# Two layers: differential attention with convolution, RWKV recurrence, gated FFNs

A Trainium2 kernel in Tile, and a series of changes to it. Each change is traced through the code, then its result is given.

The kernel runs a differential-attention and convolution mixer, a gated FFN, an RWKV mixer and a second FFN over 1024 tokens of width 1024, with most large matmuls done as three products of high and low halves. Working tiles come from rotating pools: 40 `u` slots, 6 `w`, 2 `raw`, and in PSUM 2 `A` tiles and 4 one-bank `B` tiles. In `rwkv`, eight units (four time quarters by two head groups) pass through the generators `prepare1` and `prepare2`, the function `chunks` and the generator `finish`, which `pump` interleaves. `finish` stores each unit in a DRAM tile `YS[q][g]`; `rwkv` loads these tiles back, and `out_proj` multiplies them by the output weights and hands each token tile to the layer-norm tail. Ordering comes from the dependencies that the scheduler derives from code order and from slots given at first write.

## The inputs

The reference program's inputs, by name, type and shape:

~~~text
x: float32 [1, 1024, 1024]
ev_w_in: float32 [1, 1024, 3072]
ev_conv_w: float32 [1, 3, 512]
ev_lam_q1: float32 [1, 64]
ev_lam_k1: float32 [1, 64]
ev_lam_q2: float32 [1, 64]
ev_lam_k2: float32 [1, 64]
ev_subln_g: float32 [1, 128]
ev_w_out: float32 [1, 1024, 1024]
rw_mix: float32 [1, 6, 1024]
rw_w_r: float32 [1, 1024, 1024]
rw_w_k: float32 [1, 1024, 1024]
rw_w_v: float32 [1, 1024, 1024]
rw_w_o: float32 [1, 1024, 1024]
rw_w0: float32 [1, 1024]
rw_w1: float32 [1, 1024, 64]
rw_w2: float32 [1, 64, 1024]
rw_a0: float32 [1, 1024]
rw_a1: float32 [1, 1024, 64]
rw_a2: float32 [1, 64, 1024]
rw_g1: float32 [1, 1024, 160]
rw_g2: float32 [1, 160, 1024]
rw_k_k: float32 [1, 1024]
rw_k_a: float32 [1, 1024]
rw_r_k: float32 [1, 16, 64]
rw_gn_g: float32 [1, 1024]
rw_gn_b: float32 [1, 1024]
rw_v0: float32 [0, 1024]
rw_v1: float32 [0, 1024, 32]
rw_v2: float32 [0, 32, 1024]
ffn_w_up: float32 [2, 1024, 5632]
ffn_conv_w: float32 [2, 3, 5632]
ffn_conv_b: float32 [2, 5632]
ffn_w_down: float32 [2, 2816, 1024]
ln1_g: float32 [2, 1024]
ln1_b: float32 [2, 1024]
ln2_g: float32 [2, 1024]
ln2_b: float32 [2, 1024]
~~~

## The kernel

This version passes the check below. Parts that the changes do not touch are left out, as marked.

~~~python
import itertools
import math
from contextlib import ExitStack
import numpy as np
import concourse.bass as bass
import concourse.tile as tile
from concourse import mybir
from concourse._compat import with_exitstack
F32 = mybir.dt.float32
F32R = mybir.dt.float32r
AF = mybir.ActivationFunctionType
ALU = mybir.AluOpType
AX = mybir.AxisListType
P = 128
T = 1024
D = 1024
KT = D // P
FF = 2816
NC = FF // P
ALPHA = 4.0 ** 0.25
LN_EPS = 1e-5
GN_EPS = 64e-5
SUB_EPS = 1e-5
LAM_INIT = 0.8 - 0.6 * math.exp(-0.0)
DECAY_C = math.exp(-0.5)
NEG = -1.0e30
AHEAD = 1500
_cols = {}
_n = 0
for _name, _w in (
    ("conv", 12), ("subg", 1),
    ("f0w", 132), ("f0b", 44), ("f1w", 132), ("f1b", 44),
    ("mix", 48), ("w0", 8), ("a0", 8), ("kk", 8), ("ka", 8), ("rk", 8), ("gng", 8), ("gnb", 8),
    ("l0g", 8), ("l0b", 8), ("l1g", 8), ("l1b", 8), ("l2g", 8), ("l2b", 8),
):
    _cols[_name] = (_n, _w)
    _n += _w
NPAR = _n
class Kern:
    def __init__(self, ctx, tc, ins, out):
# ... lines 41 to 44 left out
        self.pu = ctx.enter_context(tc.tile_pool(name="pu", bufs=40))
        self.pw = ctx.enter_context(tc.tile_pool(name="pw", bufs=6))
        self.pr = ctx.enter_context(tc.tile_pool(name="pr", bufs=2))
        self.ph = ctx.enter_context(tc.tile_pool(name="ph", bufs=2))
        self.ps = ctx.enter_context(tc.tile_pool(name="ps", bufs=4))
        self.pc = ctx.enter_context(tc.tile_pool(name="pc", bufs=1))
        self.pA = ctx.enter_context(tc.tile_pool(name="pA", bufs=2, space=bass.MemoryType.PSUM))
        self.pB = ctx.enter_context(tc.tile_pool(name="pB", bufs=4, space=bass.MemoryType.PSUM))
        self.pd = ctx.enter_context(tc.tile_pool(name="pd", bufs=1, space=bass.MemoryType.DRAM))
        self.par = self.pc.tile([P, NPAR], F32, name="par")
        nc.sync.dma_start(self.par, ins["par"])
        self.ident = self.pc.tile([P, P], F32, name="ident")
        nc.sync.dma_start(self.ident, ins["ident"])
        self.mhalf = self.pc.tile([P, 16], F32, name="mhalf")
        nc.vector.memset(self.mhalf, -0.5)
    def nm(self, s):
        self.uid += 1
        return f"{s}_{self.uid}"
    def U(self, s="u", dt=F32, shape=(P, 1024)):
        return self.pu.tile(list(shape), dt, tag="u", name=self.nm(s))
    def W(self, s="w", dt=F32R):
        return self.pw.tile([P, 1024], dt, tag="w", name=self.nm(s))
    def RAW(self, s="raw"):
        return self.pr.tile([P, 1024], F32, tag="raw", name=self.nm(s))
    def H(self, s="h"):
        return self.ph.tile([P, 512], F32, tag="h", name=self.nm(s))
    def S(self, w, s="s", tag=None, bufs=None):
        kw = {"bufs": bufs} if bufs else {}
        return self.ps.tile([P, w], F32, tag=tag or f"s{w}", name=self.nm(s), **kw)
    def A(self, s="psA"):
        return self.pA.tile([P, 1024], F32, tag="A", name=self.nm(s))
    def B(self, s="psB"):
        return self.pB.tile([P, 512], F32, tag="B", name=self.nm(s))
    def pc_(self, name, i=0):
        o, w = _cols[name]
        return self.par[:, o + i:o + i + 1]
    def split(self, raw, hi, lo):
        self.nc.scalar.copy(hi, raw)
        self.nc.vector.tensor_sub(lo, raw, hi.bitcast(F32))
    def load_split(self, src, alloc, s="w"):
        raw = self.RAW()
        self.nc.sync.dma_start(raw, src)
        hi, lo = alloc(s + "h", F32R), alloc(s + "l", F32R)
        self.split(raw, hi, lo)
        return hi, lo
    def mm3(self, ps, ah, al, bh, bl, first, last):
        nc = self.nc
        nc.tensor.matmul(ps, ah, bh, start=first, stop=False)
        nc.tensor.matmul(ps, ah, bl, start=False, stop=False)
        nc.tensor.matmul(ps, al, bh, start=False, stop=last)
    def split_half(self, src, s="x"):
        t = self.U(s, F32R)
        self.nc.scalar.copy(t[:, :512], src)
        self.nc.vector.tensor_sub(t[:, 512:], src, t[:, :512].bitcast(F32))
        return t
    def col_tile(self, ps, wh, wl, xs, h):
        for kt in range(KT):
            ks = slice(kt * P, kt * P + P)
            x = xs[h][kt]
            self.mm3(ps, wh[:, ks], wl[:, ks], x[:, :512], x[:, 512:], kt == 0, kt == KT - 1)
    def ln_stats(self, r):
        nc = self.nc
        st = self.S(12, "bst")
        for j in range(2):
            nc.vector.bn_stats(st[:, j * 6:j * 6 + 6], r[:, j * 512:j * 512 + 512])
        mv = self.S(2, "mv")
        nc.vector.bn_aggr(mv, st)
        rs = self.S(1, "rstd")
        nc.gpsimd.tensor_scalar(rs, mv[:, 1:2], 1.0, LN_EPS, ALU.mult, ALU.add)
        nc.gpsimd.tensor_tensor(rs, rs, self.mhalf[:, 0:1], op=ALU.pow)
        return mv, rs
    def ln_norm(self, r):
        mv, rs = self.ln_stats(r)
        self.nc.vector.tensor_scalar(r, r, mv[:, 0:1], rs, ALU.subtract, ALU.mult)
        return r
    def bc_row(self, src_row, scale=None):
        t = self.U("bc")
        self.nc.sync.dma_start(t, src_row.broadcast_to([P, D]))
        if scale is not None:
            self.nc.gpsimd.tensor_scalar(t, t, scale, 0.0, ALU.mult, ALU.add)
        return t
    def ln_affine(self, dst, z, gbc, bbc, eng):
        eng.tensor_tensor(dst, z, gbc, op=ALU.mult)
        eng.tensor_tensor(dst, dst, bbc, op=ALU.add)
    def to_channels(self, zs, half, gname, bname, xs=None, xf=None):
        nc = self.nc
        hs = slice(half * 512, half * 512 + 512)
        for kt in range(KT):
            ps = self.B("tp")
            for j in range(4):
                nc.tensor.transpose(ps[:, j * P:j * P + P], zs[j][:, kt * P:kt * P + P], self.ident)
            dst = xf[kt][:, hs] if xf is not None else self.H("xfull")
            nc.scalar.activation(dst, ps, AF.Identity, bias=self.pc_(bname, kt), scale=self.pc_(gname, kt))
            if xs is not None:
                x = self.U("x", F32R)
                nc.vector.tensor_copy(x[:, :512], dst)
                nc.vector.tensor_sub(x[:, 512:], dst, x[:, :512].bitcast(F32))
                xs[half].append(x)
    def ffn(self, l, xs, acc, tail):
        nc = self.nc
        wup, wdn = self.ins["wup"], self.ins["wdn"]
        groups = [list(range(2 * i, 2 * i + 2)) for i in range(9)] + [[18, 19, 20, 21]]
        bname, wname = f"f{l}b", f"f{l}w"
        for gi, grp in enumerate(groups):
            gt, wd = [], []
            for c in grp:
                wd.append(self.load_split(wdn[l, c], self.U, "wd"))
                cv = []
                for part in range(2):
                    ct = part * NC + c
                    wh, wl = self.load_split(wup[l, ct], self.W, "wu")
                    ps = self.A("up")
                    for h in range(2):
                        self.col_tile(ps[:, h * 512:h * 512 + 512], wh, wl, xs, h)
                    cc = self.U("cv")
                    nc.scalar.activation(cc, ps, AF.Identity, bias=self.pc_(bname, ct), scale=self.pc_(wname, 88 + ct))
                    nc.vector.scalar_tensor_tensor(cc[:, 1:], ps[:, :T - 1], self.pc_(wname, 44 + ct), cc[:, 1:], ALU.mult, ALU.add)
                    nc.vector.scalar_tensor_tensor(cc[:, 2:], ps[:, :T - 2], self.pc_(wname, ct), cc[:, 2:], ALU.mult, ALU.add)
                    if part == 0:
                        nc.scalar.activation(cc, cc, AF.Silu)
                    cv.append(cc)
                nc.vector.tensor_mul(cv[1], cv[0], cv[1])
                gh, gl = self.U("gh", F32R), self.U("gl", F32R)
                self.split(cv[1], gh, gl)
                gt.append((gh, gl))
            last = gi == len(groups) - 1
            n = len(grp)
            for t in range(8):
                tsl = slice(t * P, t * P + P)
                for dh in range(2):
                    ds_ = slice(dh * 512, dh * 512 + 512)
                    ps = self.B("dn")
                    for i in range(n):
                        self.mm3(ps, gt[i][0][:, tsl], gt[i][1][:, tsl], wd[i][0][:, ds_], wd[i][1][:, ds_], i == 0, i == n - 1)
                    nc.vector.tensor_add(acc[t][:, ds_], acc[t][:, ds_], ps)
                if last:
                    tail(t, acc[t])
    def make_tail(self, gi, bi, row, mode):
        nc = self.nc
        res = {"acc": [], "z": []}
        if mode == "out":
            res["g"], res["b"] = self.bc_row(row[0]), self.bc_row(row[1])
        else:
            res["g"], res["b"] = self.bc_row(row[0], ALPHA), self.bc_row(row[1], ALPHA)
        def tail(t, r):
            z = self.ln_norm(r)
            if mode == "out":
                o = self.U("o")
                self.ln_affine(o, z, res["g"], res["b"], nc.vector if t >= 5 else nc.gpsimd)
                nc.sync.dma_start(self.out[t * P:t * P + P, :], o)
                return
            if t == 0:
                if mode == "hl":
                    res["xs"] = [[], []]
                else:
                    res["xf"] = [self.U("xf") for _ in range(KT)]
            res["z"].append(z)
            an = self.U("acc")
            self.ln_affine(an, z, res["g"], res["b"], nc.gpsimd)
            if mode == "f32":
                nc.sync.dma_start(res["spill"][t], an)
            else:
                res["acc"].append(an)
            if t % 4 == 3:
                zs = res["z"][t - 3:t + 1]
                self.to_channels(zs, t // 4, gi, bi, res.get("xs"), res.get("xf"))
        return tail, res
    def out_proj(self, w, yhl, resid, tail):
        nc = self.nc
        ws = [self.load_split(w[kt], self.W if kt < 3 else self.U, "wo") for kt in range(KT)]
        for t in range(8):
            r = self.U("res")
            nc.sync.dma_start(r, resid[t])
            for dh in range(2):
                ds_ = slice(dh * 512, dh * 512 + 512)
                ps = self.B("op")
                for kt in range(KT):
                    yh, yl = yhl(kt, t)
                    self.mm3(ps, yh, yl, ws[kt][0][:, ds_], ws[kt][1][:, ds_], kt == 0, kt == KT - 1)
                tail(t, r, dh, ps)
    def mixer0(self):
        nc, ins = self.nc, self.ins
        xs = [[], []]
        for kt in range(KT):
            raw = self.RAW()
            nc.sync.dma_start(raw, ins["xT"][kt])
            for h in range(2):
                xs[h].append(self.split_half(raw[:, h * 512:h * 512 + 512]))
        cosT = self.U("cos")
        sinT = self.U("sin")
        mneg = self.pc.tile([P, P], F32, tag="sq", name="mneg")
        ones = self.pc.tile([P, 1], F32, name="ones")
        nc.sync.dma_start(cosT, ins["cosT"])
        nc.sync.dma_start(sinT, ins["sinT"])
        nc.sync.dma_start(mneg, ins["mneg"])
        nc.vector.memset(ones, 1.0)
        subg = self.pc.tile([P, 1], F32, name="subg")
        nc.gpsimd.tensor_scalar(subg, self.pc_("subg"), 1.0 - LAM_INIT, 0.0, ALU.mult, ALU.add)
        lamt = self.H("lam")
        lamv = lamt[:, 0:256].rearrange("p (a b) -> p a b", b=64)
        nc.sync.dma_start(lamv, ins["lam"].broadcast_to([P, 4, 64]))
        lam = self.pc.tile([P, 4], F32, name="lam")
        lp = lamt[:, 256:384].rearrange("p (a b) -> p a b", b=64)
        nc.vector.tensor_mul(lp[:, 0, :], lamv[:, 0, :], lamv[:, 1, :])
        nc.vector.tensor_mul(lp[:, 1, :], lamv[:, 2, :], lamv[:, 3, :])
# ... lines 250 to 257 left out
        def proj_half(w, h):
            ps = self.B("pj")
            self.col_tile(ps, w[0], w[1], xs, h)
            return ps
        def qk_unit(hd, which):
            w = self.load_split(win[12 + which * 4 + hd], self.W, "wq")
            f, rot = self.U("qf"), self.U("qr")
            for h in range(2):
                ps = proj_half(w, h)
                nc.scalar.activation(f[:, h * 512:h * 512 + 512], ps, AF.Copy, scale=0.125 if which == 0 else 1.0)
                yield
            for b in range(2):
# ... lines 270 to 273 left out
            nc.vector.tensor_add(f, f, rot)
            hi, lo = self.U("qh", F32R), self.U("ql", F32R)
            self.split(f, hi, lo)
            qk[hd, which] = (hi, lo)
            yield
        def v_unit(hd):
            w = self.load_split(win[20 + hd], self.W, "wv")
            f = self.U("vf")
            for h in range(2):
                ps = proj_half(w, h)
                nc.scalar.copy(f[:, h * 512:h * 512 + 512], ps)
                yield
            hi, lo = self.U("vh", F32R), self.U("vl", F32R)
            for h in range(2):
                ps = self.B("vt")
# ... lines 289 to 291 left out
                hs = slice(h * 512, h * 512 + 512)
                nc.scalar.copy(hi[:, hs], ps)
                nc.vector.tensor_sub(lo[:, hs], ps, hi[:, hs].bitcast(F32))
            vt[hd] = (hi, lo)
            yield
        def conv_unit(ct):
            w = self.load_split(win[4 + ct], self.W, "wc")
            c = self.U("cc")
            for h in range(2):
                ps = proj_half(w, h)
                nc.scalar.copy(c[:, h * 512:h * 512 + 512], ps)
                yield
            w = self.load_split(win[8 + ct], self.W, "wc")
            u = self.U("cu")
            for h in range(2):
# ... lines 307 to 312 left out
            nc.vector.scalar_tensor_tensor(c[:, 2:], u[:, :T - 2], self.pc_("conv", ct), c[:, 2:], ALU.mult, ALU.add)
            w = self.load_split(win[ct], self.W, "wc")
            for h in range(2):
                ps = proj_half(w, h)
# ... lines 317 to 320 left out
        def softmax_tile(hd, i, ats, sub):
            L = (i + 1) * P
# ... lines 323 to 326 left out
            for m in range(2):
# ... lines 328 to 330 left out
                for c0 in range(0, L, 512):
                    cs = slice(c0, min(c0 + 512, L))
                    self.mm3(ps[:, cs], qh[ms, qs], ql[ms, qs], kh[ms, cs], kl[ms, cs], True, True)
                nc.vector.tensor_add(ps[:, i * P:L], ps[:, i * P:L], mneg)
                mx = self.S(1, "mx")
                nc.vector.tensor_reduce(mx, ps[:, :L], axis=AX.X, op=ALU.max, negate=True)
                p = self.U("p")
                nc.scalar.activation(p[:, :L], ps[:, :L], AF.Exp, bias=mx, accum_out=zz[:, m:m + 1])
# ... lines 339 to 354 left out
        def attention(hd, pump):
            ot = self.U("ot")
            yb[hd] = ot
            for qp in range(4):
# ... lines 359 to 366 left out
                for j in range(nj):
                    o = 0 if j < nj - 1 else P
                    js = slice(j * P, j * P + P)
                    g, b = j // 4, (j % 4) * 256
# ... lines 371 to 375 left out
            for t in range(8):
                nc.tensor.matmul(ps[:, t:t + 1], sq[:, t * P:t * P + P], ones, start=True, stop=True)
            rs = self.S(8, "rs")
            nc.vector.tensor_scalar(rs, ps[:, :8], 1.0 / P, SUB_EPS, ALU.mult, ALU.add)
# ... lines 380 to 384 left out
                    nc.tensor.transpose(ps[:, j * P:j * P + P], rs[:, t:t + 1].broadcast_to([P, P]), self.ident)
                hs = slice(h * 512, h * 512 + 512)
                nc.vector.scalar_tensor_tensor(ot[:, hs], ot[:, hs], subg, ps, ALU.mult, ALU.mult)
        def seq(*gens):
            for g in gens:
                yield from g
        def run_all(g):
            for _ in g:
                pass
        run_all(seq(qk_unit(0, 0), qk_unit(0, 1), v_unit(0)))
        for hd in range(4):
            if hd < 3:
                fill = seq(qk_unit(hd + 1, 0), qk_unit(hd + 1, 1), v_unit(hd + 1), conv_unit(hd))
            else:
                fill = seq(conv_unit(3))
            attention(hd, lambda: (next(fill, None), next(fill, None)))
            run_all(fill)
        return self.token_operand(ya + yb)
    def token_operand(self, fs):
        ys = [[self.split_half(f[:, h * 512:h * 512 + 512], "y") for f in fs] for h in range(2)]
        def get(kt, t):
            y, o = ys[t // 4][kt], (t % 4) * P
            return y[:, o:o + P], y[:, 512 + o:512 + o + P]
        return get
    def rwkv(self, xf):
        nc, ins = self.nc, self.ins
        pc, pd = self.pc, self.pd
        par = self.par
        mixo = _cols["mix"][0]
        der = pc.tile([P, 80], F32, name="der")
        nc.vector.tensor_scalar(der[:, 0:48], par[:, mixo:mixo + 48], -1.0, 1.0, ALU.mult, ALU.add)
        for i, n in enumerate(("w0", "a0", "ka")):
            o = _cols[n][0]
            nc.vector.tensor_scalar(der[:, 48 + 8 * i:56 + 8 * i], par[:, o:o + 8], 0.5, 0.0, ALU.mult, ALU.add)
        nc.vector.tensor_scalar(der[:, 72:80], der[:, 64:72], -1.0, 1.0, ALU.mult, ALU.add)
        onem = lambda i: der[:, i:i + 1]
        hw0, ha0, hka, omk = (lambda c: der[:, 48 + c:49 + c]), (lambda c: der[:, 56 + c:57 + c]), (lambda c: der[:, 64 + c:65 + c]), (lambda c: der[:, 72 + c:73 + c])
        ind = pc.tile([P, 2], F32, name="ind")
        nc.sync.dma_start(ind, ins["ind"])
        blk = pc.tile([P, P], F32, tag="sq", name="blk")
        nc.sync.dma_start(blk, ins["blk"])
        msk = pc.tile([P, P], F32, name="msk")
        nc.sync.dma_start(msk, ins["msk"])
        gc = pc.tile([P, 2, 2, 2, 16], F32, name="gc")
        gateS = [pd.tile([4, P, T], F32, name=f"gateS{i}") for i in range(2)]
        rTS = [pd.tile([P, T], F32, name=f"rTS{i}") for i in range(8)]
        boS = [pd.tile([P, T], F32, name=f"boS{i}") for i in range(8)]
        xfS = [pd.tile([P, T], F32, name=f"xfS{i}") for i in range(8)]
        for kt in range(KT):
            nc.sync.dma_start(xfS[kt], xf[kt])
        bvS = [pd.tile([4, P, T], F32, name=f"bvS{i}") for i in range(2)]
        vS = [pd.tile([8, P, 512], F32, name=f"vS{i}") for i in range(2)]
        kS = [[pd.tile([4, P, 2, 512], F32, name=f"kS{q}_{i}") for i in range(2)] for q in range(4)]
        def variant(i, kt, x=None, h=None, eng=None):
            xm = self.U("xm")
            x = xf[kt] if x is None else x
            o, n = (0, T) if h is None else (h * 512, 512)
            nc.scalar.activation(xm[:, :n], x[:, o:o + n], AF.Identity, scale=onem(i * 8 + kt))
            f = 0 if o else 1
            (eng or nc.vector).scalar_tensor_tensor(xm[:, f:n], x[:, o + f - 1:o + n - 1], self.pc_("mix", i * 8 + kt), xm[:, f:n], ALU.mult, ALU.add)
            return xm
        def ahead(items, make, n=2):
            made = []
            for j in range(len(items) + n):
                if j < len(items):
                    made.append(make(items[j]))
                if j >= n:
                    yield items[j - n], made[j - n]
        def split2(src):
            t = self.U("xv", F32R)
            nc.vector.tensor_copy(t[:, :512], src)
            nc.vector.tensor_sub(t[:, 512:], src, t[:, :512].bitcast(F32))
            return t
        def spread(i, src=None):
            xs = [[], []]
            def make(kt):
                x = None
                if src is not None:
                    x = self.U("xf")
                    nc.sync.dma_start(x, src[kt])
                return variant(i, kt, x)
            for kt, xm in ahead(range(KT), make):
                for h in range(2):
                    xs[h].append(split2(xm[:, h * 512:h * 512 + 512]))
                yield
            return xs
        def lora1(steps):
            lws, pss = {}, {}
            for i, js in steps:
                for j in js:
                    lws[j] = self.W("lw", F32)
                    nc.sync.dma_start(lws[j], ins["lo1"][j])
                    pss[j] = [self.B("lo") for _ in range(2)]
            yield
            for kt, xms in ahead(range(KT), lambda kt: [variant(i, kt) for i, _ in steps]):
                for (i, js), xm in zip(steps, xms):
                    for j in js:
                        for h in range(2):
                            nc.tensor.matmul(pss[j][h], lws[j][:, kt * P:kt * P + P], xm[:, h * 512:h * 512 + 512], start=kt == 0, stop=kt == KT - 1)
                yield
            return pss
# ... lines 486 to 488 left out
        def loras():
            pss = yield from lora1([(5, (2, 3))])
            gf, gf2, tmp = self.U("gf"), self.U("gf2"), self.U("gtmp", F32R)
            for j, g in ((2, gf), (3, gf2)):
                for h in range(2):
                    nc.scalar.activation(g[:, h * 512:h * 512 + 512], pss[j][h], AF.Tanh, scale=0.5)
                nc.vector.tensor_scalar(g, g, 0.5, 0.5, ALU.mult, ALU.add)
            self.split(gf, gah, gal)
            nc.vector.tensor_copy(tmp, gf2)
            nc.vector.tensor_copy(gst, gf2)
# ... lines 499 to 509 left out
        def project(xs, w, evac):
            for ct in range(8):
                wh, wl = self.load_split(w[ct], self.W, "wp")
                ps = self.A("pr")
                for h in range(2):
                    self.col_tile(ps[:, h * 512:h * 512 + 512], wh, wl, xs, h)
                    if h == 0:
                        yield
                evac(ct, ps)
                yield
        def drain(gen, n=1000):
            for _ in range(n):
                try:
                    next(gen)
                except StopIteration as e:
                    return e.value
        def r_evac(ct, ps):
            f = self.U("rT")
            nc.scalar.copy(f, ps)
            nc.sync.dma_start(rTS[ct], f)
# ... lines 530 to 558 left out
        def lora2_w(j, lo_first):
            raw = self.RAW()
            nc.sync.dma_start(raw, ins["lo2"][j])
            st, tmp = self.U("l2s", F32R), self.U("l2t", F32R)
            hi, lo = (slice(64, 128), slice(0, 64)) if lo_first else (slice(0, 64), slice(64, 128))
            nc.scalar.copy(tmp, raw)
            nc.scalar.copy(st[hi, :], raw[hi, :])
            nc.vector.tensor_sub(st[lo, :], raw[lo, :], tmp[lo, :].bitcast(F32))
            return st
# ... lines 568 to 575 left out
        half = lambda h: slice(h * 64, h * 64 + 64)
        def lora2(st, rows, hi, cs):
            pss = []
            for h in range(2):
                hs = slice(h * 512, h * 512 + 512)
                ps = self.B("l2")
                nc.tensor.matmul(ps, st[:, cs], hi[:, hs], start=True, stop=False)
                nc.tensor.matmul(ps, st[rows, cs], hid[rows, hs], start=False, stop=True)
                pss.append(ps)
            return pss
# ... lines 586 to 650 left out
        def k_step(ct, psk):
            if ct == 7:
                xv.append(drain(spread(3, xfS)))
            if parts:
                drain(parts[-1])
            parts.append(k_evac(ct, psk))
            drain(parts[-1], 1)
# ... lines 658 to 680 left out
        ST = pc.tile([P, 2, 256], F32, name="ST")
        nc.gpsimd.memset(ST, 0.0)
        YS = [[pd.tile([P, 1024], F32, name=f"YS{q}_{i}") for i in range(2)] for q in range(4)]
        mbc = [msk[:, j * 64:j * 64 + 64].rearrange("p (o b t) -> p o b t", o=1, b=1).broadcast_to([P, 2, 2, 64]) for j in range(2)]
        Z = [self.W("z", F32) for _ in range(2)]
        for z in Z:
            nc.gpsimd.memset(z, 0.0)
        def prepare1(q, g, u):
            XS, AR, BKT = [], [], []
            tD = pd.tile([2, 32, 32, 32], F32, name=self.nm("tD"))
# ... lines 691 to 724 left out
            G = self.U("G")
# ... lines 726 to 729 left out
            R = self.W("R", F32)
# ... lines 731 to 745 left out
            tT = pd.tile([2, 32, 16, 2, 32], F32, name=self.nm("tT"))
            tU = pd.tile([32, 32, 32], F32, name=self.nm("tU"))
# ... lines 748 to 752 left out
        def prepare2(q, g, u):
            XS, tT, tU = u["XS"], u["tT"], u["tU"]
            TT = self.U("TT")
# ... lines 756 to 783 left out
            XV = []
            RB = self.U("rb")
# ... lines 786 to 797 left out
        def chunks(work, pump):
            ps_ = self.A("sq")
            po_ = self.B("po")
            at = []
            for w, (i, c) in enumerate(work):
                (q, g), u = units[i], U_[i]
                if c == 0:
                    u["O"] = self.U("O")
                    for s in range(2):
                        nc.scalar.copy(u["XV"][s][half(s), 0:256], ST[half(s), g, :])
                at.append((q, g, u, c, ps_[:, w * 512:w * 512 + 512], po_[:, w * 256:w * 256 + 256]))
            xss = []
            with hot():
                for q, g, u, c, ps, po in at:
                    for n, s, F, o, _ in heads:
                        nc.tensor.matmul(ps[F, n * 64:n * 64 + 64], u["XS"][s][:, o + c * 64:o + c * 64 + 64], u["XV"][s][:, c * 256 + n * 64:c * 256 + n * 64 + 64], start=True, stop=True)
                    xs = self.S(256, "xs")
                    nc.scalar.copy(xs, ps[:, 0:256])
                    xss.append(xs)
            for w, (q, g, u, c, ps, po) in enumerate(at):
                for n, s, F, _, _ in heads:
                    nc.tensor.matmul(po[F, n * 64:n * 64 + 64], u["RB"][F, n * 256 + c * 64:n * 256 + c * 64 + 64], u["XV"][s][F, c * 256 + n * 64:c * 256 + n * 64 + 64], start=w == 0 and n == 0, stop=False)
            pump()
            with hot():
                for (q, g, u, c, ps, po), xs in zip(at, xss):
                    for n, s, F, o, _ in heads:
                        nc.tensor.matmul(ps[F, 256 + n * 64:320 + n * 64], u["TT"][F, o + c * 64:o + c * 64 + 64], xs[F, n * 64:n * 64 + 64], start=True, stop=True)
                    for s in range(2):
                        nc.scalar.copy(u["XV"][s][half(s), c * 256:c * 256 + 256], ps[half(s), 256:512])
            pump()
            with hot():
                for q, g, u, c, ps, po in at:
                    if q == 3 and c == 3:
                        continue
                    for n, s, F, _, o in heads:
                        nc.tensor.matmul(ps[F, n * 64:n * 64 + 64], u["BKT"][s][:, o + c * P:o + c * P + 64], u["XV"][s][:, c * 256 + n * 64:c * 256 + n * 64 + 64], start=True, stop=True)
                    sm = self.S(256, "sm")
                    nc.vector.tensor_add(sm, ps[:, 0:256], ST[:, g, :])
                    gv = lambda F: gc[F, g, :, :, 4 * q + c:4 * q + c + 1].rearrange("p a h o -> p (a h) o").broadcast_to([F.stop - F.start, 4, 64])
                    v4 = lambda ap: ap.rearrange("p (n v) -> p n v", v=64)
                    if c < 3:
                        for s in range(2):
                            F = half(s)
                            nc.vector.tensor_tensor(v4(u["XV"][s][F, c * 256 + 256:c * 256 + 512]), v4(sm[F, :]), gv(F), op=ALU.mult)
                    eng = nc.gpsimd if c < 3 else nc.vector
                    eng.tensor_tensor(v4(ST[:, g, :]), v4(sm), gv(slice(0, P)), op=ALU.mult)
            pump()
            for w, (q, g, u, c, ps, po) in enumerate(at):
                for n, s, F, o, _ in heads:
                    nc.tensor.matmul(po[F, n * 64:n * 64 + 64], u["AR"][s][:, o + c * 64:o + c * 64 + 64], u["XV"][s][:, c * 256 + n * 64:c * 256 + n * 64 + 64], start=False, stop=w == len(at) - 1 and n == 3)
            for q, g, u, c, ps, po in at:
                nc.scalar.copy(u["O"][:, c * 256:c * 256 + 256], po)
            pump()
        def finish(q, g, O):
            bv, gt = self.RAW("bv"), self.RAW("gt")
            for t, src in ((bv, bvS), (gt, gateS)):
                nc.sync.dma_start(t.rearrange("p (i t) -> p i t", i=4), src[g][:, :, q * 256:q * 256 + 256].rearrange("i p t -> p i t"))
            Ov = O.rearrange("p (h v) -> p h v", v=64)
            mu = self.S(16, "gmu")
            nc.vector.tensor_reduce(mu, Ov, axis=AX.X, op=ALU.add)
            nc.vector.tensor_scalar(mu, mu, 1.0 / 64, None, ALU.mult)
            bc = lambda t: t.rearrange("p (h o) -> p h o", o=1).broadcast_to([P, 16, 64])
            nc.gpsimd.tensor_tensor(Ov, Ov, bc(mu), op=ALU.subtract)
            yield
            Y = self.W("Y", F32)
            nc.scalar.activation(Y, O, AF.Square)
            vr = self.S(16, "gvr")
            nc.vector.tensor_reduce(vr, Y.rearrange("p (h v) -> p h v", v=64), axis=AX.X, op=ALU.add)
            nc.vector.tensor_scalar(vr, vr, 1.0 / 64, GN_EPS, ALU.mult, ALU.add)
            nc.gpsimd.tensor_tensor(vr, vr, self.mhalf, op=ALU.pow)
            nc.gpsimd.tensor_tensor(Ov, Ov, bc(vr), op=ALU.mult)
            yield
            for i in range(2):
                pt = self.B("yt")
                for c in range(4):
                    nc.tensor.transpose(pt[:, c * P:c * P + P], O[:, c * 256 + i * P:c * 256 + i * P + P], self.ident)
                for s in range(2):
                    pr = 2 * s + i
                    kt = 4 * g + pr
                    nc.scalar.activation(Y[:, pr * 256:pr * 256 + 256].rearrange("p (c t) -> p c t", t=64), pt.rearrange("p (c s t) -> p c s t", s=2, t=64)[:, :, s, :],
                                         AF.Identity, scale=self.pc_("gng", kt), bias=self.pc_("gnb", kt))
                yield
            nc.gpsimd.tensor_tensor(Y, Y, bv, op=ALU.add)
            nc.gpsimd.tensor_tensor(Y, Y, gt, op=ALU.mult)
            nc.sync.dma_start(YS[q][g], Y)
            yield
        units = [(q, g) for q in range(4) for g in range(2)]
        n_u = len(units)
        U_ = [{} for _ in range(n_u)]
        none = iter(())
        p1 = lambda i: prepare1(*units[i], U_[i]) if i < n_u else none
        p2 = lambda i: prepare2(*units[i], U_[i]) if i < n_u else none
        def chain(*gens):
            for gen in gens:
                yield from gen
        second = p2(0)
        pre = chain(p1(0), itertools.islice(second, 3), p1(1), second)
        vgen = project(xv[0], ins["wv"], v_evac)
        for ct in range(8):
            drain(vgen, 1)
            drain(pre, 2)
            drain(vgen, 1)
            drain(pre, 1)
        drain(vgen)
        drain(pre)
        tail = none
        for i in range(n_u + 1):
            g1, g2, tl = p1(i + 2), p2(i + 1), tail
            count = [0]
            def pump():
                p = count[0]
                count[0] += 1
                if p in (0, 4, 5, 6):
                    drain(g2, 1)
                drain(g1, 1)
                if p in (0, 2, 4, 5, 7):
                    drain(tl, 1)
            for h in range(2):
                chunks(([(i - 1, 2 + h)] if i else []) + ([(i, h)] if i < n_u else []), pump)
            drain(tl)
            drain(g2)
            drain(g1)
            tail = finish(*units[i - 1], U_[i - 1]["O"]) if i else none
        drain(tail)
        hl = [[self.load_split(YS[q][g], self.U, "yh") for g in range(2)] for q in range(4)]
        def get(kt, t):
            h, l = hl[t // 2][kt // 4]
            o = (kt % 4) * 256 + (t % 2) * P
            return h[:, o:o + P], l[:, o:o + P]
        return get
def build(tc, ins, out, stop=None):
    with ExitStack() as ctx:
        k = Kern(ctx, tc, ins, out)
        nc = k.nc
        def res_tail(alpha, tail):
            def f(t, r, dh, ps):
                ds_ = slice(dh * 512, dh * 512 + 512)
                nc.vector.scalar_tensor_tensor(r[:, ds_], r[:, ds_], alpha, ps, ALU.mult, ALU.add)
                if dh == 1:
                    tail(t, r)
            return f
        y0 = k.mixer0()
        tail, r0 = k.make_tail("l0g", "l0b", (ins["lng"][0:1, :], ins["lnb"][0:1, :]), "hl")
        x = ins["x"]
        k.out_proj(ins["wout"], y0, [x[t * P:t * P + P, :] for t in range(8)], res_tail(ALPHA, tail))
        if stop == "m0":
            for t in range(8):
                nc.sync.dma_start(out[t * P:t * P + P, :], r0["acc"][t])
            return
        if stop == "f0":
            tail, r1 = k.make_tail("l1g", "l1b", (ins["lng"][1:2, :], ins["lnb"][1:2, :]), "out")
            k.ffn(0, r0["xs"], r0["acc"], tail)
            return
        tail, r1 = k.make_tail("l1g", "l1b", (ins["lng"][1:2, :], ins["lnb"][1:2, :]), "f32")
        r1["spill"] = [k.pd.tile([P, D], F32, name=f"resS{t}") for t in range(8)]
        k.ffn(0, r0["xs"], r0["acc"], tail)
        y1 = k.rwkv(r1["xf"])
        tail, r2 = k.make_tail("l2g", "l2b", (ins["lng"][2:3, :], ins["lnb"][2:3, :]), "hl")
        k.out_proj(ins["wo"], y1, r1["spill"], res_tail(1.0, tail))
        if stop == "m1":
            for t in range(8):
                nc.sync.dma_start(out[t * P:t * P + P, :], r2["acc"][t])
            return
        tail, _ = k.make_tail(None, None, (ins["lng"][3:4, :], ins["lnb"][3:4, :]), "out")
        k.ffn(1, r2["xs"], r2["acc"], tail)
def pack(inputs):
    f = {n: np.asarray(v) for n, v in inputs.items()}
    o = {}
    x = f["x"][0]
    o["x"] = np.ascontiguousarray(x)
    o["xT"] = np.ascontiguousarray(x.T).reshape(KT, P, T)
    def cols(w):
        n = w.shape[1] // P
        return np.ascontiguousarray(w.reshape(KT, P, n, P).transpose(2, 1, 0, 3)).reshape(n, P, KT * P)
    o["win"] = cols(f["ev_w_in"][0])
    o["wout"] = np.ascontiguousarray(f["ev_w_out"][0]).reshape(KT, P, D)
    o["wup"] = np.stack([cols(f["ffn_w_up"][l]) for l in range(2)])
    o["wdn"] = np.ascontiguousarray(f["ffn_w_down"]).reshape(2, NC, P, D)
    for n, s in (("wr", "rw_w_r"), ("wk", "rw_w_k"), ("wv", "rw_w_v")):
        o[n] = cols(f[s][0])
    o["wo"] = np.ascontiguousarray(f["rw_w_o"][0]).reshape(KT, P, D)
    def lo1(w, reps):
        w = np.concatenate([w] * reps, axis=1)
        w = np.concatenate([w, w[:, :P - w.shape[1]]], axis=1) if w.shape[1] < P else w
        return np.ascontiguousarray(w.reshape(KT, P, P).transpose(1, 0, 2)).reshape(P, KT * P)
    g1, g2 = f["rw_g1"][0], f["rw_g2"][0]
    o["lo1"] = np.stack([lo1(f["rw_w1"][0], 2), lo1(f["rw_a1"][0], 2), lo1(g1[:, :P], 1), lo1(g1[:, P:], 4)])
# ... lines 985 to 987 left out
    def put(name, a):
        a = np.asarray(a).reshape(-1, P).T
        c, w = _cols[name]
        assert a.shape[1] == w, (name, a.shape)
        par[:, c:c + w] = a
# ... lines 993 to 998 left out
    for n, s in (("w0", "rw_w0"), ("a0", "rw_a0"), ("kk", "rw_k_k"), ("ka", "rw_k_a"), ("rk", "rw_r_k"),
                 ("gng", "rw_gn_g"), ("gnb", "rw_gn_b")):
        put(n, f[s][0])
    lng = np.stack([f["ln1_g"][0], f["ln2_g"][0], f["ln1_g"][1], f["ln2_g"][1]])
    lnb = np.stack([f["ln1_b"][0], f["ln2_b"][0], f["ln1_b"][1], f["ln2_b"][1]])
    o["lng"], o["lnb"] = lng, lnb
    for i in range(3):
        put(f"l{i}g", lng[i])
        put(f"l{i}b", lnb[i])
    o["par"] = par
    o["lam"] = np.stack([f["ev_lam_q1"][0], f["ev_lam_k1"][0], f["ev_lam_q2"][0], f["ev_lam_k2"][0]])[None]
    o["ident"] = np.eye(P, dtype=np.float32)
    pw = (10000.0 ** (np.arange(0, 64, 2) / 64.0)).astype(np.float32)
    inv = np.float32(1.0) / pw
    ang = (np.arange(T, dtype=np.float32)[:, None] * inv[None, :]).astype(np.float64)
    c, s = np.cos(ang).astype(np.float32).T, np.sin(ang).astype(np.float32).T
    o["cosT"] = np.ascontiguousarray(np.concatenate([c, c, c, c]))
    o["sinT"] = np.ascontiguousarray(np.concatenate([-s, s, -s, s]))
    i = np.arange(P)
    o["mneg"] = np.where(i[None, :] <= i[:, None], 0.0, NEG).astype(np.float32)
    o["ind"] = (i[:, None] // 64 == np.arange(2)[None, :]).astype(np.float32)
    o["blk"] = (i[:, None] // 64 == i[None, :] // 64).astype(np.float32)
    s_, t_ = i[:, None] % 64, i[None, :] % 64
    o["msk"] = np.where(i[None, :] < 64, s_ < t_, s_ <= t_).astype(np.float32)
    o["cmask"] = (np.arange(T)[None, :] % 64 != 0).astype(np.float32)
    return {n: np.ascontiguousarray(v) for n, v in o.items()}
def kernel(**inputs):
    import concourse.bacc as bacc
    from concourse.bass_utils import run_bass_kernel_spmd
    arrays = pack(inputs)
    nc = bacc.Bacc("TRN2", target_bir_lowering=False, num_devices=1)
    ins = {n: nc.dram_tensor(n, a.shape, mybir.dt.from_np(a.dtype), kind="ExternalInput").ap() for n, a in arrays.items()}
    out = nc.dram_tensor("out", (T, D), F32, kind="ExternalOutput").ap()
    with tile.TileContext(nc, schedule_with_timeline_sim=True) as tc:
        build(tc, ins, out)
    r = run_bass_kernel_spmd(nc, [arrays], core_ids=[0])
    return r.results[0]["out"].reshape(1, T, D)
~~~

## The check

Each version is built for the chip and then run in the instruction-level simulator with its race detector on. The run must end, and the outputs must be finite and agree with the reference within bounds. A version can fail by a data race (a PSUM bank conflict among them), a semaphore race, a deadlock, NaN or inf, wrong values, a read of memory that it has not written, or a refusal by the build. The simulator fills memory that was never written with NaN and refuses most reads of bytes that still belong to an earlier tile. Tile gives a tile its slot at its first write; tiles of one tag take their slots in the order in which the code first writes them, while other ready work may be reordered; a deadlock over slots is found when the kernel is built.

## Change 1, to the kernel above

~~~diff
--- before.py
+++ after.py
@@ -209,9 +209,10 @@
                 zs = res["z"][t - 3:t + 1]
                 self.to_channels(zs, t // 4, gi, bi, res.get("xs"), res.get("xf"))
         return tail, res
-    def out_proj(self, w, yhl, resid, tail):
+    def out_proj(self, w, yhl, resid, tail, in_w=3):
         nc = self.nc
-        ws = [self.load_split(w[kt], self.W if kt < 3 else self.U, "wo") for kt in range(KT)]
+        ws = [self.load_split(w[kt], self.W if kt < in_w else self.U, "wo") for kt in range(KT)]
+        yield
         for t in range(8):
             r = self.U("res")
             nc.sync.dma_start(r, resid[t])
@@ -221,7 +222,10 @@
                 for kt in range(KT):
                     yh, yl = yhl(kt, t)
                     self.mm3(ps, yh, yl, ws[kt][0][:, ds_], ws[kt][1][:, ds_], kt == 0, kt == KT - 1)
-                tail(t, r, dh, ps)
+                    if kt % 4 == 3:
+                        if kt == KT - 1:
+                            tail(t, r, dh, ps)
+                        yield
     def mixer0(self):
         nc, ins = self.nc, self.ins
         xs = [[], []]
@@ -406,7 +410,7 @@
             y, o = ys[t // 4][kt], (t % 4) * P
             return y[:, o:o + P], y[:, 512 + o:512 + o + P]
         return get
-    def rwkv(self, xf):
+    def rwkv(self, xf, then):
         nc, ins = self.nc, self.ins
         pc, pd = self.pc, self.pd
         par = self.par
@@ -900,7 +904,22 @@
             drain(pre, 1)
         drain(vgen)
         drain(pre)
+        hl = {}
+        def get(kt, t):
+            q, g = t // 2, kt // 4
+            if (q, g) not in hl:
+                hi, lo = self.U("yh", F32R), self.U("yl", F32R)
+                raw = lo.bitcast(F32)
+                nc.sync.dma_start(raw, YS[q][g])
+                self.split(raw, hi, lo)
+                hl[q, g] = hi, lo
+            h, l = hl[q, g]
+            o = (kt % 4) * 256 + (t % 2) * P
+            return h[:, o:o + P], l[:, o:o + P]
+        after = then(get)
         tail = none
+        steps = {(7, p): 1 for p in range(6, 10)}
+        steps.update({(8, p): 2 for p in range(10)})
         for i in range(n_u + 1):
             g1, g2, tl = p1(i + 2), p2(i + 1), tail
             count = [0]
@@ -912,19 +931,20 @@
                 drain(g1, 1)
                 if p in (0, 2, 4, 5, 7):
                     drain(tl, 1)
+                drain(after, steps.get((i, p), 0))
             for h in range(2):
                 chunks(([(i - 1, 2 + h)] if i else []) + ([(i, h)] if i < n_u else []), pump)
+                if i == n_u - 1 and h == 0:
+                    drain(after, 1)
             drain(tl)
             drain(g2)
             drain(g1)
             tail = finish(*units[i - 1], U_[i - 1]["O"]) if i else none
+        for _ in range(5):
+            drain(tail, 1)
+            drain(after, 1)
         drain(tail)
-        hl = [[self.load_split(YS[q][g], self.U, "yh") for g in range(2)] for q in range(4)]
-        def get(kt, t):
-            h, l = hl[t // 2][kt // 4]
-            o = (kt % 4) * 256 + (t % 2) * P
-            return h[:, o:o + P], l[:, o:o + P]
-        return get
+        drain(after)
 def build(tc, ins, out, stop=None):
     with ExitStack() as ctx:
         k = Kern(ctx, tc, ins, out)
@@ -939,7 +959,8 @@
         y0 = k.mixer0()
         tail, r0 = k.make_tail("l0g", "l0b", (ins["lng"][0:1, :], ins["lnb"][0:1, :]), "hl")
         x = ins["x"]
-        k.out_proj(ins["wout"], y0, [x[t * P:t * P + P, :] for t in range(8)], res_tail(ALPHA, tail))
+        for _ in k.out_proj(ins["wout"], y0, [x[t * P:t * P + P, :] for t in range(8)], res_tail(ALPHA, tail)):
+            pass
         if stop == "m0":
             for t in range(8):
                 nc.sync.dma_start(out[t * P:t * P + P, :], r0["acc"][t])
@@ -951,9 +972,12 @@
         tail, r1 = k.make_tail("l1g", "l1b", (ins["lng"][1:2, :], ins["lnb"][1:2, :]), "f32")
         r1["spill"] = [k.pd.tile([P, D], F32, name=f"resS{t}") for t in range(8)]
         k.ffn(0, r0["xs"], r0["acc"], tail)
-        y1 = k.rwkv(r1["xf"])
-        tail, r2 = k.make_tail("l2g", "l2b", (ins["lng"][2:3, :], ins["lnb"][2:3, :]), "hl")
-        k.out_proj(ins["wo"], y1, r1["spill"], res_tail(1.0, tail))
+        r2 = {}
+        def mix_out(get):
+            tail, res = k.make_tail("l2g", "l2b", (ins["lng"][2:3, :], ins["lnb"][2:3, :]), "hl")
+            yield from k.out_proj(ins["wo"], get, r1["spill"], res_tail(1.0, tail), in_w=0)
+            r2.update(res)
+        k.rwkv(r1["xf"], mix_out)
         if stop == "m1":
             for t in range(8):
                 nc.sync.dma_start(out[t * P:t * P + P, :], r2["acc"][t])
~~~

The change makes `out_proj` a generator stepped inside the `rwkv` unit loop, with all `ws` tiles in `U` and `YS` loaded on demand through `lo`. Two things are to be checked: whether each `YS[q][g]` is written by `finish` before `get` first loads it, and whether the `u` and `B` slots taken by `out_proj` leave the remaining `chunks` and `finish` work able to proceed.

`finish` yields five times and issues `nc.sync.dma_start(YS[q][g], Y)` before the fifth; pumps 0, 2, 4, 5 and 7 step it. Units 0 to 5 are stored by pump 7 of `i == 7`, unit 6 by pump 7 of `i == 8`, unit 7 in the fifth closing pass. `out_proj` yields once after `ws`, then four times per `t`: steps 1 to 3 fall in `i == 7`, 4 to 19 in `i == 8`, 20 to 24 in the closing loop. Step 26 opens `t == 6` in the final `drain(after)`, so every load follows its store.

After step 1 `chunks` and `finish` write no new `u` tile, and `po`, `op`, `yt` fill three of four `B` slots. The weights' `raw` tiles wait for `bv` and `gt` of unit 5, whose `yt` tiles come before the first `op`. From the first `op` on, with up to eleven `u` tiles of unit 7, the code-order count stays within 39. At `t == 6` it is 40: 2 `bc`, 16 weights, 8 `x`, 7 `acc`, 3 `r`, 4 `yh`/`yl`. The `r` of `t == 7` waits only for matmuls that do not read it and that free the weights.

Verdict: it passes the check.

Result: the version passed the check.

## Change 2, on top of change 1

~~~diff
--- before.py
+++ after.py
@@ -919,7 +919,7 @@
         after = then(get)
         tail = none
         steps = {(7, p): 1 for p in range(6, 10)}
-        steps.update({(8, p): 2 for p in range(10)})
+        steps.update({(8, p): 1 + p % 2 for p in range(10)})
         for i in range(n_u + 1):
             g1, g2, tl = p1(i + 2), p2(i + 1), tail
             count = [0]
@@ -942,7 +942,7 @@
             tail = finish(*units[i - 1], U_[i - 1]["O"]) if i else none
         for _ in range(5):
             drain(tail, 1)
-            drain(after, 1)
+            drain(after, 3)
         drain(tail)
         drain(after)
 def build(tc, ins, out, stop=None):
~~~

The change alternates one and two `after` steps per pump in the last unit iteration and drains three `after` steps per `finish` step in the closing loop. Two things are to be checked: whether the `u` and `B` tiles of `out_proj` and `finish` obtain slots in the new code order, and whether `finish` has stored `YS[3][1]` before `get` issues its load.

`out_proj` yields once after `ws` and four times per `t`. Steps 1 to 3 run in `i == 7`; `1 + p % 2` sums to 12 over eight pumps, so steps 4 to 15 run in `i == 8`; the closing passes run 16 to 30. An `op` tile opens at an even step and closes at the next, so with `po` and one `yt` at most three of four `B` slots are held. The eight `x` tiles of `t == 3` come at step 17, when `chunks` is over: 2 `bc`, 16 weights, 4 `r`, 4 `acc`, 8 `x` and one `O` make 35 `u` slots. No wait closes on itself there.

`finish` stores in its fifth step. Unit 6 stores `YS[3][0]` at pump 7 of `i == 8`. Unit 7 takes one step per closing pass, so `YS[3][1]` is stored in pass five. Pass four runs steps 25, 26 and 27. Step 27 is `t == 6`, `dh == 0`, `kt` 4 to 7, where `get` loads `YS[3][1]`. No earlier line writes that tile, so the load has nothing to wait for and fetches unwritten memory.

Verdict: it produces NaN or inf.

Result: the version produced NaN or inf.

~~~text
NonfiniteError: YS3_1_10812 has 131072 nan elements, 100%
~~~

## Change 3, on top of change 1

~~~diff
--- before.py
+++ after.py
@@ -222,10 +222,8 @@
                 for kt in range(KT):
                     yh, yl = yhl(kt, t)
                     self.mm3(ps, yh, yl, ws[kt][0][:, ds_], ws[kt][1][:, ds_], kt == 0, kt == KT - 1)
-                    if kt % 4 == 3:
-                        if kt == KT - 1:
-                            tail(t, r, dh, ps)
-                        yield
+                tail(t, r, dh, ps)
+            yield
     def mixer0(self):
         nc, ins = self.nc, self.ins
         xs = [[], []]
@@ -908,18 +906,12 @@
         def get(kt, t):
             q, g = t // 2, kt // 4
             if (q, g) not in hl:
-                hi, lo = self.U("yh", F32R), self.U("yl", F32R)
-                raw = lo.bitcast(F32)
-                nc.sync.dma_start(raw, YS[q][g])
-                self.split(raw, hi, lo)
-                hl[q, g] = hi, lo
+                hl[q, g] = self.load_split(YS[q][g], self.U, "yh")
             h, l = hl[q, g]
             o = (kt % 4) * 256 + (t % 2) * P
             return h[:, o:o + P], l[:, o:o + P]
         after = then(get)
         tail = none
-        steps = {(7, p): 1 for p in range(6, 10)}
-        steps.update({(8, p): 2 for p in range(10)})
         for i in range(n_u + 1):
             g1, g2, tl = p1(i + 2), p2(i + 1), tail
             count = [0]
@@ -931,7 +923,8 @@
                 drain(g1, 1)
                 if p in (0, 2, 4, 5, 7):
                     drain(tl, 1)
-                drain(after, steps.get((i, p), 0))
+                if i == n_u and p == 4:
+                    drain(after, 1)
             for h in range(2):
                 chunks(([(i - 1, 2 + h)] if i else []) + ([(i, h)] if i < n_u else []), pump)
                 if i == n_u - 1 and h == 0:
~~~

The change makes `out_proj` yield once per token tile, loads `YS` through `load_split` with a `RAW` tile, and steps `after` at one pump of the last iteration. Two things are to be checked: whether every `YS[q][g]` is stored before `get` loads it, and whether the `raw` slots held by `bv` and `gt` can be released without waiting on `B` tiles that follow `out_proj`'s.

`out_proj` yields after `ws` and then once per `t`. Step 2, at pump 4 of `i == 8`, is `t == 0`; the closing loop runs `t` 1 to 5; `drain(after)` runs 6 and 7. Units 0 to 5 are stored by pump 7 of `i == 7`, unit 6 by pump 7 of `i == 8`, unit 7 in the fifth closing pass. Every load of `YS` follows its store.

`finish` for unit 6 takes `bv` and `gt` at pump 0 of `i == 8`, which fills both `raw` slots. They are read only by the final `nc.gpsimd.tensor_tensor` lines on `Y`, and `Y` needs both `yt` tiles. The first is written in pump 4, the second in pump 5. Between them stand the two `op` tiles of `t == 0`.

The circle closes so: the `raw` of `load_split` waits for `bv` or `gt`; these wait for the second `yt`; that tile, of tag `B`, may be first written only after both `op` tiles; the first `op` matmul reads `yh`, which `split` fills from `raw`. A free `B` slot does not help, and the build deadlocks.

Verdict: it deadlocks.

Result: the version deadlocked.

~~~text
DeadlockException: Deadlock detected!
Tile raw_2217_15403 (needed by I-15404, InstDMACopy from kernel.py::86) is waiting for a slot of tag 'raw' of pool 'pr' (bufs=2); all of that tag's slots are held by bv_2205_15326, gt_2206_15327.
If the tiles on a line above must be live at the same time, raise bufs= for their tag or give some of them another tag.
  line 1049, in kernel: with tile.TileContext(nc, schedule_with_timeline_sim=True) as tc:
~~~

## Change 4, on top of change 1

~~~diff
--- before.py
+++ after.py
@@ -919,7 +919,7 @@
         after = then(get)
         tail = none
         steps = {(7, p): 1 for p in range(6, 10)}
-        steps.update({(8, p): 2 for p in range(10)})
+        steps.update({(8, p): 1 + p % 2 for p in range(10)})
         for i in range(n_u + 1):
             g1, g2, tl = p1(i + 2), p2(i + 1), tail
             count = [0]
~~~

The change replaces two `after` steps per pump in the last unit iteration by one at even and two at odd pumps. Two things are to be checked: whether each `YS[q][g]` is stored by `finish` before the `after` step that loads it, and whether the `op` tile left open across a yield keeps its `B` slot and partial sum until its `tail` call.

Steps 1 to 3 of `after` run in `i == 7`. `1 + p % 2` sums to 12 over pumps 0 to 7, so steps 4 to 15 run in `i == 8` and 16 to 20 in the closing loop. Step `2 + 4t` opens token tile `t`. `YS[2]` is first loaded at step 18; its units 4 and 5 were stored by pump 7 of `i == 7`. `YS[3]` is first loaded at step 26, in the final `drain(after)`. Unit 6 was stored at pump 7 of `i == 8` and unit 7 in the fifth closing pass.

An `op` opens at an even step and closes at the next odd one, so in `i == 8` it is open from pump 0 to 1, 1 to 2, 4 to 5 and 5 to 6. Its last reader is the `scalar_tensor_tensor` of `res_tail`, so its slot stays taken; with `po` and one `yt`, three of four are in use. The tile is 512 fp32 columns, one bank. The Trainium skill's PSUM page says a first matmul clears written bits in its own bank only. Matmuls for `po` and `yt` use other banks, and `kt == 4` adds with `start=False`.

Verdict: it passes the check.

Result: the version passed the check.
